# A change to a kernel

A Trainium2 kernel in Tile. Each change is traced through the code before it is run; then its result is given, and at the end why.

## The inputs

From the reference program:

~~~python
D_MODEL = 1024
BATCH = 1
SEQ = 256
DEPTH = 1
CHUNK = 64
N_MEM = 256
EPS = 1e-6
SB_HEADS = 8
SB_HEAD_DIM = 64
SB_WIDTH = SB_HEADS * SB_HEAD_DIM
SB_Q_BLOCK = 128
GDN_HEADS = 4
GDN_HEAD_DIM = 128
GDN_WIDTH = GDN_HEADS * GDN_HEAD_DIM
CONV_WIDTH = 4
X_HEADS = 4
X_HEAD_DIM = D_MODEL // X_HEADS
PEER_HEADS = 8
PEER_KEYS = 128
PEER_EXPERTS = PEER_KEYS * PEER_KEYS
PEER_TOPK = 16
PEER_QDIM = 256
PEER_TOKEN_BLOCK = 128
IN_SPLIT_SIZES = (SB_WIDTH, SB_WIDTH, SB_WIDTH, GDN_WIDTH, GDN_WIDTH, GDN_WIDTH, GDN_WIDTH,
                  GDN_HEADS, GDN_HEADS, D_MODEL, D_MODEL)
IN_COLS = 3 * SB_WIDTH + 4 * GDN_WIDTH + 2 * GDN_HEADS + 2 * D_MODEL
GLA_HEADS = 4
GLA_DK = 128
GLA_DV = 128
GLA_LOWRANK = 16
GLA_TAU = 16.0
GLA_QK = GLA_HEADS * GLA_DK
GLA_V = GLA_HEADS * GLA_DV
SGU_GROUPS = 4
SGU_GROUP_DIM = 128
SGU_BLOCK = 128
SGU_W = SGU_GROUPS * SGU_GROUP_DIM
PEER_DKEY = 256
PEER_NKEYS = 128
PEER_EXPERTS_2 = PEER_NKEYS * PEER_NKEYS
def setup_inputs(seed=0):
    out = dict(first_inputs(seed))
    for name, value in second_inputs(seed + 1).items():
        if name != "x":
            out[name + "_2"] = value
    return out
def setup_inputs(seed=0):
    import zlib
    import numpy as np
    out = dict(_drawn_inputs(seed))
    spreads = {}
    factors = {'g_cross': 3.327,
     'g_mem': 2.79,
     'gla_norm_g_2': 67.424,
     'sgu_ln_g_2': 154.462,
     'sgu_ln_b_2': 156.218,
     'sgu_b_2': 74.261,
     'g_peer': 3.065,
     'norm2_g_2': 21.175}
    for name, (base, spread) in spreads.items():
        noise = np.random.default_rng([zlib.crc32(name.encode()), seed]).standard_normal(out[name].shape)
        drawn = base * np.exp(spread * noise) if base else spread * noise
        out[name] = __import__('jax').numpy.asarray(drawn.astype(out[name].dtype))
    for name, factor in factors.items():
        out[name] = (out[name] * factor).astype(out[name].dtype)
    return out
~~~

## The kernel

This version passes the check below. Parts that the changes do not touch are left out, as marked.

~~~python
from itertools import islice
import numpy as np
import concourse.bass as bass
from concourse import mybir
F32 = mybir.dt.float32
F32R = mybir.dt.float32r
BF16 = mybir.dt.bfloat16
I32 = mybir.dt.int32
U32 = mybir.dt.uint32
AF = mybir.ActivationFunctionType
ALU = mybir.AluOpType
AX = mybir.AxisListType
PSUM = bass.MemoryType.PSUM
DRAM = bass.MemoryType.DRAM
T = 256
D = 1024
EPS = 1e-6
NEG = -3.0e38
SM = {}
CT = {}
MIX = set()
def _cols(w):
    k, c = w.shape
    return np.ascontiguousarray(w.reshape(k // 128, 128, c // 128, 128).transpose(2, 1, 0, 3))
def _rows(w):
    k, c = w.shape
    return np.ascontiguousarray(w.reshape(k // 256, 2, 128, c).transpose(0, 2, 1, 3))
def _vec(v):
    return np.ascontiguousarray(v.reshape(-1, 128).T)
def _rep(v):
    return np.ascontiguousarray(np.broadcast_to(v.reshape(1, -1), (128, v.size)))
def _consts():
    i = np.arange(128)
    p, f = i[:, None], i[None, :]
    same = (p // 64) == (f // 64)
    lv = lambda s, p, f: (p // (2 * s) == f // (2 * s)) & ((p // s) % 2 == 1) & ((f // s) % 2 == 0)
    out = [
        ("ident", p == f),
        ("ones", np.ones((128, 128))),
        ("rev", same & (p > f)),
        ("iota", np.broadcast_to(f, (128, 128))),
        ("chunk", np.arange(2)[None, :] == p // 64),
    ]
    mix = [
        ("ninc", -1.0 * (p >= f)),
        ("lt", p < f),
        ("nbig", -1e30 * (p >= f)),
        ("nones", -np.ones((128, 128))),
        ("cum", same & (p <= f)),
        ("incl", same & (f >= p)),
        ("lv1", lv(1, p, f)),
    ] + [(f"lt{s}", lv(s, f, p)) for s in (2, 4, 8, 16, 32)]
    res = []
    for group in (out, mix):
        n = 0
        for name, a in group:
            CT[name] = (n, a.shape[1])
            n += a.shape[1]
        res.append(np.ascontiguousarray(np.concatenate([np.asarray(a, np.float32) for _, a in group], 1)))
    MIX.update(name for name, _ in mix)
    return res
def prepare(inp):
    a = {k: np.asarray(v) for k, v in inp.items()}
    s = {k: (v[0] if k not in ("x", "mem", "g_final", "final_g_2") else v) for k, v in a.items()}
    tr = lambda x: np.ascontiguousarray(x[0].reshape(T, 8, 128).transpose(2, 1, 0))
# ... lines 66 to 121 left out
class Vec:
    def __init__(self, tiles):
        self.tiles = tiles
    def __getitem__(self, k):
        return self.tiles[k // 4][:, k % 4, :]
class Blocks:
    def __init__(self, half):
        self.half = half
    def __getitem__(self, k):
        return self.half[k // 4][:, k % 4 * 128:k % 4 * 128 + 128]
def some(*gens):
    for g in gens:
        yield from g
def drain(g):
    for _ in g:
        pass
def mix(a, b):
    credit = 0.0
    while True:
        if credit <= 0:
            v = next(b, None)
            if v is None:
                yield from a
                return
        else:
            v = next(a, None)
            if v is None:
                yield from b
                return
        credit -= v
        yield v
class Norm:
    pass
class Net:
    SPARE = 2.6, 1.2, 1.2
    AHEAD = 46
    UP = 1.9
    def __init__(self, tc, I, out, taps=None):
        self.tc, self.nc, self.I, self.out, self.taps = tc, tc.nc, I, out, taps
        self.fns, self.loaded = [], None
    def tap(self, name, ap):
        if self.taps and name in self.taps:
            self.nc.sync.dma_start(self.taps[name], ap)
    def tapv(self, name, v):
        if self.taps and name in self.taps:
            for i, t in enumerate(v.tiles):
                self.nc.sync.dma_start(self.taps[name][:, 4 * i:4 * i + 4, :], t)
    def c(self, name, n=None):
        o, w = CT[name]
        if name in MIX:
            return self.masks[o // 1024][:, o % 1024:o % 1024 + w]
        return self.const[:, o:o + (n or w)]
    def s(self, name):
        o, w = SM[name]
        return self.small[:, o:o + w]
    def big(self, name, shape=(1024,), dt=F32):
        return self.pbig.tile([128] + list(shape), dt, tag="big", name=name)
    def bigs(self, name, n, dt=F32):
        return Vec([self.big(f"{name}{i}", (4, 256), dt) for i in range(n // 4)])
    def mm(self, name="mm"):
        return self.pps.tile([128, 512], F32, tag="mm", bufs=4, name=name)
    def ac(self, name="ac"):
        return self.pps.tile([128, 512], F32, tag="ac", bufs=4, name=name)
    def sm(self, name, n, dt=F32, bufs=1):
        return self.psm.tile([128, n], dt, tag=name, bufs=bufs, name=name)
    def split(self, hi, lo, src):
        self.nc.scalar.activation(hi, src, AF.Copy)
        self.nc.vector.tensor_tensor(lo, src, hi.bitcast(F32), ALU.subtract)
    def weight(self, ap):
        raw = self.pw.tile([128, 1024], F32, tag="raw", bufs=4, name="raw")
        self.nc.sync.dma_start(raw, ap)
        wh, wl = [], []
        for i in range(2):
            wh.append(self.pw.tile([128, 512], F32R, tag="wh", bufs=4, name="wh"))
            wl.append(self.pw.tile([128, 512], F32R, tag="wl", bufs=4, name="wl"))
            self.split(wh[i], wl[i], raw[:, 512 * i:512 * i + 512])
        return Blocks(wh), Blocks(wl)
    def mm3(self, out, pairs):
        n = 3 * len(pairs)
        i = 0
        for ah, al, bh, bl in pairs:
            for l, r in ((ah, bh), (ah, bl), (al, bh)):
                self.nc.tensor.matmul(out, l, r, start=i == 0, stop=i == n - 1)
                i += 1
    def dense(self, w, n, act, use, cost=0.3):
        xh, xl = act
        for ct in range(n):
            wh, wl = self.weight(w[ct].rearrange("p k c -> p (k c)"))
            if ct % 2 == 0:
                ps = self.mm()
            o = ps[:, (ct % 2) * 256:(ct % 2) * 256 + 256]
            self.mm3(o, [(wh[k], wl[k], xh[k], xl[k]) for k in range(8)])
            if ct % 2 == 1 or ct == n - 1:
                use(ct // 2, ps if ct % 2 == 1 else ps[:, :256])
            yield -self.spare
    def dense_half(self, w, n, act, use):
        xh, xl = act
        for cp in range(n):
            wh, wl = self.weight(w[cp].rearrange("p a k c -> p (a k c)"))
            ps = self.mm()
            for a in range(2):
                self.mm3(ps[:, a * 256:a * 256 + 256],
                         [(wh[4 * a + k], wl[4 * a + k], xh[k], xl[k]) for k in range(4)])
            use(cp, ps)
            yield -self.spare
    def dense_tok(self, w, act, use):
        nc = self.nc
        xh, xl = act
        ps = [self.mm(), self.mm()]
        for q in range(4):
            wh, wl = self.weight(w[q].rearrange("p k c -> p (k c)"))
            for kk in range(2):
                k = 2 * q + kk
                mh, ml = wh.half[kk], wl.half[kk]
                for th in range(2):
                    sl = slice(th * 128, th * 128 + 128)
                    for j, (l, r) in enumerate(((xh[k][:, sl], mh), (xh[k][:, sl], ml), (xl[k][:, sl], mh))):
                        nc.tensor.matmul(ps[th], l, r, start=k == 0 and j == 0, stop=k == 7 and j == 2)
            if q == 3:
                for th in range(2):
                    use(th, ps[th])
            yield -self.spare
    def rsqrt(self, y, v, name):
        nc, ts, tt = self.nc, self.nc.vector.tensor_scalar, self.nc.vector.tensor_tensor
        n = v.shape[-1]
        i, a, w = self.sm("rqi", 16, I32)[:, :n], self.sm("rqa", 16)[:, :n], self.sm("rqw", 16)[:, :n]
        ts(i, v.bitcast(I32), 1, None, ALU.arith_shift_right)
        ts(y.bitcast(I32), i, -1.0, float(0x5f3759df), ALU.mult, ALU.add)
        ts(w, v, -0.5, None, ALU.mult)
        for _ in range(3):
            tt(a, y, y, ALU.mult)
            tt(a, a, w, ALU.mult)
            nc.vector.scalar_tensor_tensor(y, a, 1.5, y, ALU.add, ALU.mult)
    def spread(self, cols, n, out=None):
        nc = self.nc
        dg = self.big("dg", (8, 128))
        nc.vector.tensor_tensor(dg[:, 0:n, :], self.c("ident").unsqueeze(1).broadcast_to([128, n, 128]),
                                cols.unsqueeze(2).broadcast_to([128, n, 128]), ALU.mult)
        res = []
        for b in range(0, n, 4):
            m = min(4, n - b)
            ps = self.ac("spread")
            nc.tensor.matmul(ps[:, 0:m * 128], self.c("ones"), dg[:, b:b + m, :], start=True, stop=True)
            res.append(ps)
        return res
    def norm(self, x, g, name, stats=True):
        nc = self.nc
        N = Norm()
        N.act = Vec([]), Vec([])
        for i in range(2):
            N.act[0].tiles.append(self.big(f"{name}h{i}", (4, 256), F32R))
            N.act[1].tiles.append(self.big(f"{name}l{i}", (4, 256), F32R))
        for k in range(8):
            h, l, gk = N.act[0][k], N.act[1][k], g[:, k:k + 1]
            if k % 2 == 0:
                nc.scalar.activation(h, x[k], AF.Copy, scale=gk)
            else:
                nc.vector.tensor_scalar(h, x[k], gk, None, ALU.mult)
            nc.vector.scalar_tensor_tensor(l, x[k], gk, h.bitcast(F32), ALU.mult, ALU.subtract)
        if not stats:
            return N
        ss = self.ac("ss")
        sqs = []
        for b in range(2):
            sq = self.big("sq", (4, 256))
            sqs.append(sq)
            for k in range(0, 4, 2):
                nc.scalar.activation(sq[:, k:k + 2, :], x.pair(4 * b + k), AF.Square)
        for th in range(2):
            for k in range(8):
                nc.tensor.matmul(ss[:, th:th + 1], sqs[k // 4][:, k % 4, 128 * th:128 * th + 128],
                                 self.c("ones", 1), start=k == 0, stop=k == 7)
        v = self.sm("nv", 2)
        nc.vector.tensor_scalar(v, ss[:, 0:2], 1.0 / D, EPS, ALU.mult, ALU.add)
        N.rc = self.sm("rc", 2, bufs=3)
        self.rsqrt(N.rc, v, name)
        self.rows(N, name)
        return N
    def rows(self, N, name):
        N.rb = self.sm("rb", 256, bufs=3)
        self.nc.scalar.activation(N.rb, self.spread(N.rc, 2)[0][:, 0:256], AF.Copy)
    def copies(self, v, N, scale=1.0):
        def use(cp, ps):
            dst = v.tiles[cp // 2][:, 2 * (cp % 2):2 * (cp % 2) + 2, :]
            self.scaled(dst, ps, N, scale)
        return use
    def scaled(self, dst, ps, N, scale=1.0, n=2):
        src = ps.rearrange("p (a t) -> p a t", a=n)
        rb = N.rb.unsqueeze(1).broadcast_to([128, n, 256])
        if scale == 1.0:
            self.nc.vector.tensor_tensor(dst, src, rb, ALU.mult)
        else:
            self.nc.vector.scalar_tensor_tensor(dst, src, scale, rb, ALU.mult, ALU.mult)
    def act(self, y, name="xn"):
        h, l = [], []
        for i, t in enumerate(y.tiles):
            h.append(self.big(f"{name}h{i}", (4, 256), F32R))
            l.append(self.big(f"{name}l{i}", (4, 256), F32R))
            for k in range(0, 4, 2):
                self.split(h[i][:, k:k + 2, :], l[i][:, k:k + 2, :], t[:, k:k + 2, :])
        return Vec(h), Vec(l)
    def tables(self, which):
        nc = self.nc
        ld = mybir.InstLoadActFuncSet(name=nc.get_next_instruction_name(), act_func_set_id=which,
                                      engine=mybir.EngineType.Activation)
        nc.scalar.add_instruction(ld)
        for i in self.fns:
            self.after(ld, i)
        self.fns, self.loaded = [], ld
    def after(self, x, y):
        self.tc.add_manual_dep(x, y.name, mybir.DependencyInfo(mybir.DependencyClass.NoSync,
                                                               mybir.DependencyReason.DATA), reason="tables")
    def fn(self, *args, **kw):
        i = self.nc.scalar.activation(*args, **kw).ins
        if self.loaded is not None:
            self.after(i, self.loaded)
        self.fns.append(i)
    def sb_attention(self, qk, v, o):
        nc = self.nc
        W = 384
        es, sps = [], []
        def scores(ps, h, more):
            r = slice(64 * (h % 2), 64 * (h % 2) + 64)
            q, k = qk[h // 2][r, :], qk[4 + h // 2][r, :]
            nc.tensor.matmul(ps[:, 0:256], k[:, 0:128], q, start=True, stop=not more)
            if more:
                more(0)
            nc.tensor.matmul(ps[:, 256:384], k[:, 128:256], q[:, 128:256], start=True, stop=not more)
            if more:
                more(1)
# ... lines 352 to 374 left out
            def more(kc):
                if kc == 0:
                    nc.tensor.matmul(ps[:, 0:256], self.c("ninc"), sp[:, 0:256], start=False, stop=False)
                    nc.tensor.matmul(ps[:, 128:256], self.c("nones"), sp[:, 256:384], start=False, stop=False)
                    nc.tensor.matmul(ps[:, 0:128], self.c("ident"), self.c("nbig"), start=False, stop=True)
                else:
                    nc.tensor.matmul(ps[:, 256:384], self.c("ninc"), sp[:, 256:384], start=False, stop=False)
                    nc.tensor.matmul(ps[:, 256:384], self.c("ident"), self.c("nbig"), start=False, stop=True)
# ... lines 383 to 394 left out
    def gdn(self, pads, zT, ba, out, ready):
# ... lines 396 to 433 left out
        ps = self.ac("gc")
# ... lines 435 to 442 left out
        yield 1.0
        bc8 = lambda x: x.unsqueeze(1).broadcast_to([128, 8, 128])
        col8 = lambda x: x.unsqueeze(2).broadcast_to([128, 8, 128])
        pk = lambda x, p: x[p // 2][:, 128 * (p % 2):128 * (p % 2) + 128]
        ss = self.ac("l2")
        for i, x in enumerate((k, q)):
            sq = self.big("l2sq", (4, 256))
            nc.scalar.activation(sq, x.tiles[0], AF.Square)
            for p in range(8):
                nc.tensor.matmul(ss[:, i * 8 + p:i * 8 + p + 1], sq[:, p // 2, 128 * (p % 2):128 * (p % 2) + 128],
                                 self.c("ones", 1), start=True, stop=True)
        lv = self.sm("l2v", 16)
        ts(lv, ss[:, 0:16], EPS, None, ALU.add)
        lr = self.sm("l2r", 16)
        self.rsqrt(lr, lv, "l2")
        rq = self.sm("rq", 8)
        ts(rq, lr[:, 8:16], 128.0 ** -0.5, None, ALU.mult)
        for b, rk in enumerate(self.spread(lr[:, 0:8], 8)):
            kv = k.tiles[0][:, 2 * b:2 * b + 2, :].rearrange("p k t -> p (k t)")
            tt(kv, kv, rk, ALU.mult)
        yield 3.6
        g1 = self.big("g1", (8, 128))
# ... lines 465 to 468 left out
        for b in range(2):
            sl = slice(4 * b, 4 * b + 4)
            rg = self.ac("rg")
            nc.tensor.matmul(rg, self.c("ones"), g1[:, sl, :], start=True, stop=True)
            self.fn(eg[:, sl, :], rg, AF.Exp)
            tt(dt[:, sl, :], rg.rearrange("p (j t) -> p j t", j=4),
# ... lines 475 to 484 left out
        A = self.big("A", (8, 128))
# ... lines 486 to 499 left out
        vb, kb, kd = (self.big(n, (8, 128)) for n in ("vb", "kb", "kd"))
# ... lines 501 to 508 left out
        for s in (2, 4, 8, 16, 32):
            X = self.big("X", (8, 128))
# ... lines 511 to 560 left out
        S = self.big("state", (4, 128))
        vn = self.big("vnew", (4, 128))
        for n in range(4):
            th, hf = n // 2, n % 2
            R = slice(64 * hf, 64 * hf + 64)
# ... lines 566 to 583 left out
            if n < 3:
# ... lines 585 to 587 left out
                for h in range(4):
                    if n == 0:
                        nc.vector.tensor_copy(S[:, h, :], pS[:, h * 128:h * 128 + 128])
                    else:
                        nc.vector.scalar_tensor_tensor(S[:, h, :], S[:, h, :],
                                                       eg[:, pc(h), 64 * hf + 63:64 * hf + 64],
                                                       pS[:, h * 128:h * 128 + 128], ALU.mult, ALU.add)
                yield 1.0
        nc.vector.tensor_scalar(zT.tiles[0], zT.tiles[0], self.s("gdn_norm_g"), None, ALU.mult)
        yield from self.head_norm(out, zT, rq)
    def head_norm(self, o, z, rq=None):
        nc = self.nc
        tt, ts = nc.vector.tensor_tensor, nc.vector.tensor_scalar
        sq = self.big("hsq", (4, 256))
        nc.scalar.activation(sq, o.tiles[0], AF.Square)
        ss = self.ac("hss")
        for p in range(8):
            nc.tensor.matmul(ss[:, p:p + 1], sq[:, p // 2, 128 * (p % 2):128 * (p % 2) + 128], self.c("ones", 1),
                             start=True, stop=True)
        v, r = self.sm("hnv", 8), self.sm("hnr", 8)
        if rq is None:
            ts(v, ss[:, 0:8], 1.0 / 128, EPS, ALU.mult, ALU.add)
        else:
            tt(v, rq, rq, ALU.mult)
            tt(v, v, ss[:, 0:8], ALU.mult)
            ts(v, v, 1.0 / 128, EPS, ALU.mult, ALU.add)
        self.rsqrt(r, v, "hn")
        if rq is not None:
            tt(r, r, rq, ALU.mult)
        tt(z.tiles[0], z.tiles[0], o.tiles[0], ALU.mult)
        for b, rb in enumerate(self.spread(r, 8)):
            tt(o.tiles[0][:, 2 * b:2 * b + 2, :], z.tiles[0][:, 2 * b:2 * b + 2, :],
               rb.rearrange("p (a t) -> p a t", a=2), ALU.mult)
        yield 4.5
    def branches(self, gates, wa, oa, wb, ob, wout):
        nc = self.nc
        stt = nc.vector.scalar_tensor_tensor
        for t in gates.tiles:
            self.fn(t, t, AF.Tanh, scale=0.5)
        half = lambda cp: (cp // 2, slice(2 * (cp % 2), 2 * (cp % 2) + 2))
        flat = lambda x: x.rearrange("p a t -> p (a t)")
        m = Vec([self.big(f"mgh{i}", (4, 256), F32R) for i in range(2)]), \
            Vec([self.big(f"mgl{i}", (4, 256), F32R) for i in range(2)])
        def use_a(cp, ps):
            i, sl = half(cp)
            d = flat(gates.tiles[i][:, sl, :])
            stt(d, d, 1.0, ps, ALU.add, ALU.mult)
        def use_b(cp, ps):
            i, sl = half(cp)
            d = flat(gates.tiles[2 + i][:, sl, :])
            stt(d, d, 1.0, ps, ALU.add, ALU.mult)
            nc.vector.tensor_tensor(d, d, flat(gates.tiles[i][:, sl, :]), ALU.add)
            hi, lo = flat(m[0].tiles[i][:, sl, :]), flat(m[1].tiles[i][:, sl, :])
            nc.scalar.activation(hi, d, AF.Copy, scale=0.5)
            stt(lo, d, 0.5, hi.bitcast(F32), ALU.mult, ALU.subtract)
        drain(self.dense_half(wa, 4, self.act(oa, "oa"), use_a))
        drain(self.dense_half(wb, 4, self.act(ob, "ob"), use_b))
        drain(self.dense(wout, 8, m, self.add_x))
    def add_x(self, cp, ps):
        d = self.x[:, 2 * cp:2 * cp + 2, :].rearrange("p a t -> p (a t)")
        self.nc.vector.tensor_tensor(d, d, ps, ALU.add)
    def mixer1(self):
        nc, I = self.nc, self.I
        self.tables(SILU)
        self.spare = self.SPARE[0]
        N = self.norm(self.X, self.s("g_mix"), "xn")
        xn = N.act
        pads = [self.big(f"pad{i}", (3, 259)) for i in range(4)]
        for p in pads:
            nc.gpsimd.memset(p[:, :, 0:3], 0.0)
        zT = self.bigs("zT", 4)
        order = (4, 5, 6, 7, 0, 1, 2, 3, 8, 9, 10, 11)
        def use_g(cp, ps):
            for a in range(2):
                ct = order[2 * cp + a]
                nc.vector.tensor_tensor(pads[ct // 3][:, ct % 3, 3:259], ps[:, a * 256:a * 256 + 256], N.rb, ALU.mult)
        wg = I["w_g"]
        wba = self.sm("wba", 64)
        nc.sync.dma_start(wba, I["w_ba"].rearrange("p k c -> p (k c)"))
        bh, bl = self.sm("wbh", 64, F32R), self.sm("wbl", 64, F32R)
        self.split(bh, bl, wba)
        drain(self.dense([wg[c] for c in order], 12, xn, use_g))
        ps = self.mm()
        for th in range(2):
            sl = slice(th * 128, th * 128 + 128)
            self.mm3(ps[:, th * 8:th * 8 + 8],
                     [(xn[0][k][:, sl], xn[1][k][:, sl], bh[:, k * 8:k * 8 + 8], bl[:, k * 8:k * 8 + 8])
                      for k in range(8)])
        ba = self.sm("ba", 16).rearrange("p (c n) -> p c n", c=2)
        nc.vector.tensor_tensor(ba, ps[:, 0:16].rearrange("p (c n) -> p c n", c=2),
                                N.rc.unsqueeze(2).broadcast_to([128, 2, 8]), ALU.mult)
        og = self.bigs("og", 4)
        gates = self.bigs("gate", 16)
        osb = self.bigs("osb", 4)
        kv = {}
        ready = []
        def fill():
            yield from self.dense(wg[12:16], 4, xn, self.copies(zT, N))
            self.fn(zT.tiles[0], zT.tiles[0], AF.Silu)
            ready.append(True)
            qk = self.bigs("qk", 8)
            yield from self.dense(I["w_qk"][0:4], 4, xn, self.copies(Vec(qk.tiles[:1]), N, 0.125))
            yield from self.dense(I["w_qk"][4:8], 4, xn, self.copies(Vec(qk.tiles[1:]), N))
            vs = self.big("sbv", (2, 512))
            yield from self.dense_tok(I["w_v"], xn, lambda th, ps: nc.scalar.activation(
                vs[:, th, :], ps, AF.Copy, scale=N.rc[:, th:th + 1]))
            yield from mix(self.sb_attention(qk, [vs[:, 0, :], vs[:, 1, :]], osb),
                           some(self.memory(kv), self.dense(I["w_gate"], 16, xn, self.copies(gates, N))))
        drain(mix(self.gdn(pads, zT, ba, og, ready), fill()))
        self.tapv("og", og)
        self.tapv("osb", osb)
        self.tables(EXP_TANH)
        self.branches(gates, I["w_sbu"], osb, I["w_gdu"], og, I["w_mix"])
        self.tap("x1", self.x)
        return kv
    def memory(self, kv):
        nc, I = self.nc, self.I
        m = self.bigs("mem", 8)
        for i, t in enumerate(m.tiles):
            nc.sync.dma_start(t, I["memT"][:, 4 * i:4 * i + 4, :])
        N = self.norm(Rows(m), self.s("g_mem"), "mn")
        yield 6.0
        kv["k"] = kT = self.bigs("ckT", 8)
        yield from self.dense(I["w_ck"], 8, N.act, self.copies(kT, N))
        kv["v"] = v = [self.big(f"cvv{i}", (2, 512)) for i in range(2)]
        for c in range(2):
            yield from self.dense_tok(I["w_cv"][c], N.act, lambda mc, ps: nc.scalar.activation(
                v[c][:, mc, :], ps, AF.Copy, scale=N.rc[:, mc:mc + 1]))
    def cross(self, kT, v):
        nc, I = self.nc, self.I
        N = self.norm(self.X, self.s("g_cross"), "hn")
        q = self.bigs("cxq", 8)
        oo = Vec([self.big(f"coh{i}", (4, 256), F32R) for i in range(2)]), \
            Vec([self.big(f"col{i}", (4, 256), F32R) for i in range(2)])
        def head(h):
            ps = self.ac("cs")
            for th in range(2):
                for kk in range(2):
                    nc.tensor.matmul(ps[:, th * 256:th * 256 + 256], q[2 * h + kk][:, th * 128:th * 128 + 128],
                                     kT[2 * h + kk], start=kk == 0, stop=kk == 1)
            st = self.sm("cst", 6, bufs=2)
            nc.vector.tensor_reduce(st[:, 0:2], ps.rearrange("p (c m) -> p c m", c=2), AX.X, ALU.max)
            nc.vector.tensor_scalar(st[:, 0:2], st[:, 0:2], -1.0, None, ALU.mult)
            p = self.big("cp", (2, 256))
            for th in range(2):
                self.fn(p[:, th, :], ps[:, th * 256:th * 256 + 256], AF.Exp, bias=st[:, th:th + 1],
                                     accum_out=st[:, 2 + th:3 + th])
            nc.vector.reciprocal(st[:, 4:6], st[:, 2:4])
            nc.vector.tensor_tensor(p, p, st[:, 4:6].unsqueeze(2).broadcast_to([128, 2, 256]), ALU.mult)
            pt = self.ac("cpt")
            for th in range(2):
                for mc in range(2):
                    nc.tensor.transpose(pt[:, mc * 256 + th * 128:mc * 256 + th * 128 + 128],
                                        p[:, th, mc * 128:mc * 128 + 128], self.c("ident"))
            pT = self.big("pT", (2, 256))
            nc.scalar.activation(pT.rearrange("p a t -> p (a t)"), pt, AF.Copy)
            po = self.ac("cpo")
            for dc in range(2):
                c0 = h * 256 + dc * 128
                for mc in range(2):
                    nc.tensor.matmul(po[:, dc * 256:dc * 256 + 256], v[c0 // 512][:, mc, c0 % 512:c0 % 512 + 128],
                                     pT[:, mc, :], start=mc == 0, stop=mc == 1)
            fl = lambda x: x.tiles[h // 2][:, 2 * (h % 2):2 * (h % 2) + 2, :].rearrange("p a t -> p (a t)")
            self.split(fl(oo[0]), fl(oo[1]), po)
        cq = self.copies(q, N, 1.0 / 16)
        def use(cp, ps):
            cq(cp, ps)
            head(cp)
        drain(self.dense(I["w_cq"], 8, N.act, use))
        drain(self.dense(I["w_co"], 8, oo, self.add_x))
        self.tap("x2", self.x)
    RUNS = [(0, 1, 16), (1, 1, 8), (2, 1, 5), (3, 1, 4), (4, 1, 3), (5, 3, 2), (8, 8, 1)]
    NC = 50
    def peer(self, g, wpq, sub, shared, u, v, gelu):
        nc, tc = self.nc, self.tc
        tt, ts = nc.vector.tensor_tensor, nc.vector.tensor_scalar
        N = self.norm(self.X, g, "pn")
        self.spare = self.SPARE[1]
        xn = Vec([self.big(f"pxh{i}", (4, 256), F32R) for i in range(2)]), \
            Vec([self.big(f"pxl{i}", (4, 256), F32R) for i in range(2)])
        subs = [self.big(f"sub{i}") for i in range(1 if shared else 2)]
        for i, t in enumerate(subs):
            w = min(1024, sub.shape[1])
            nc.sync.dma_start(t[:, :w], sub[:, 1024 * i:1024 * i + w])
        if shared:
            key = lambda h, p: subs[0][:, p * 128:p * 128 + 128]
        else:
            key = lambda h, p: subs[h // 4][:, (h % 4 * 2 + p) * 128:(h % 4 * 2 + p) * 128 + 128]
        st = {(hq, th): self.big(f"S{hq}{th}", (8, 128)) for hq in range(2) for th in range(2)}
        work = [self.big(f"work{i}") for i in range(2)]
        def use_q(cp, ps):
            h = cp
            qf = self.big("pq", (512,))
            self.scaled(qf.rearrange("p (a t) -> p a t", a=2), ps, N)
# ... lines 782 to 793 left out
        def route(hq, th):
            S = st[hq, th]
# ... lines 796 to 870 left out
        gd = self.pdram.tile([16, 128, 128, 16], F32, tag="gd", name="gd")
        def gates():
            for t0 in range(0, T, 4):
                if t0 % 16 == 0:
# ... lines 875 to 911 left out
        def normalized():
            for k in range(8):
                gk = g[:, k:k + 1]
                y = self.sm("pny", 256, bufs=2)
                nc.vector.scalar_tensor_tensor(y, self.X[k], gk, N.rb, ALU.mult, ALU.mult)
                self.split(xn[0][k], xn[1][k], y)
                yield 0.7
        def chain():
            yield from normalized()
            yield from route(0, 0)
            yield from route(0, 1)
            yield from dq
            yield from route(1, 0)
            yield from route(1, 1)
            yield from gates()
# ... lines 927 to 930 left out
        xt = [self.big(f"xt{i}", (1024,)) for i in range(2)]
        for th in range(2):
# ... lines 933 to 938 left out
        acc = [[self.ac("acc") for _ in range(2)] for _ in range(2)]
        gt = {}
        ops = {}
        def fetch(i0):
            for th in range(2):
                gt[i0, th] = self.big("gt", (8, 8, 16))
                nc.sync.dma_start(gt[i0, th], gd[8 * th:8 * th + 8, :, i0:i0 + 8, :].rearrange("g j i t -> j g i t"))
# ... lines 946 to 976 left out
    def between(self, acc, xt):
        nc = self.nc
        tt, ts = nc.vector.tensor_tensor, nc.vector.tensor_scalar
        gg = self.sm("gg", 8)
        tt(gg, self.s("g_final"), self.s("norm1_g_2"), ALU.mult)
        gf = self.big("gfin")
        nc.sync.dma_start(gf, self.I["gfin"][0:1, :].broadcast_to([128, 1024]))
        for th in range(2):
            for dh in range(2):
                sl = slice(512 * dh, 512 * dh + 512)
                tt(xt[th][:, sl], xt[th][:, sl], acc[th][dh], ALU.add)
        for cp in range(4):
            pt = self.mm("pot")
            for a in range(2):
                for th in range(2):
                    c = cp * 2 + a
                    nc.tensor.transpose(pt[:, a * 256 + th * 128:a * 256 + th * 128 + 128],
                                        xt[th][:, c * 128:c * 128 + 128], self.c("ident"))
            d = self.x[:, 2 * cp:2 * cp + 2, :].rearrange("p a t -> p (a t)")
            if cp % 2:
                nc.vector.tensor_copy(d, pt)
            else:
                nc.scalar.activation(d, pt, AF.Copy)
        N = self.norm(self.X, gg, "xn", stats=False)
        v, r1, r2 = self.sm("bv4", 4), self.sm("br1", 2), self.sm("br2", 2)
        for th in range(2):
            y = self.big("bty")
            nc.scalar.activation(y, xt[th], AF.Square, accum_out=v[:, th:th + 1])
            tt(xt[th], xt[th], gf, ALU.mult)
            y = self.big("bty")
            nc.scalar.activation(y, xt[th], AF.Square, accum_out=v[:, 2 + th:3 + th])
        ts(v[:, 0:2], v[:, 0:2], 1.0 / D, EPS, ALU.mult, ALU.add)
        self.rsqrt(r1, v[:, 0:2], "b1")
        w = self.sm("bw", 2)
        tt(w, r1, r1, ALU.mult)
        tt(w, w, v[:, 2:4], ALU.mult)
        ts(w, w, 1.0 / D, EPS, ALU.mult, ALU.add)
        self.rsqrt(r2, w, "b2")
        N.rc = self.sm("rc", 2, bufs=3)
        tt(N.rc, r1, r2, ALU.mult)
        self.rows(N, "xn")
        R = Norm()
        R.rc = r1
        self.rows(R, "b1")
        N.later = lambda: [nc.vector.scalar_tensor_tensor(self.X[k], self.X[k], self.s("g_final")[:, k:k + 1], R.rb,
                                                          ALU.mult, ALU.mult) for k in range(8)]
        return N
    def finish(self, acc, xt):
        nc = self.nc
        tt, ts = nc.vector.tensor_tensor, nc.vector.tensor_scalar
        gf = self.big("gfin")
        nc.sync.dma_start(gf, self.I["gfin"][1:2, :].broadcast_to([128, 1024]))
        for th in range(2):
            v, r = self.sm("fv", 3, bufs=2), self.sm("fr", 1, bufs=2)
            for dh in range(2):
                sl = slice(512 * dh, 512 * dh + 512)
                tt(xt[th][:, sl], xt[th][:, sl], acc[th][dh], ALU.add)
                y = self.big("bty", (512,))
                nc.scalar.activation(y, xt[th][:, sl], AF.Square, accum_out=v[:, dh:dh + 1])
            tt(v[:, 2:3], v[:, 0:1], v[:, 1:2], ALU.add)
            ts(v[:, 2:3], v[:, 2:3], 1.0 / D, EPS, ALU.mult, ALU.add)
            self.rsqrt(r, v[:, 2:3], "fin")
            for dh in range(2):
                sl = slice(512 * dh, 512 * dh + 512)
                nc.vector.scalar_tensor_tensor(xt[th][:, sl], xt[th][:, sl], r, gf[:, sl], ALU.mult, ALU.mult)
                nc.sync.dma_start(self.out[128 * th:128 * th + 128, sl], xt[th][:, sl])
    def mixer2(self, N):
        nc, I = self.nc, self.I
# ... lines 1045 to 1058 left out
        qT, rT, ya, yb = (self.bigs(n, 4) for n in ("gq", "rT", "ya", "yb"))
        ks, vs, sv = (self.big(n, (2, 512)) for n in ("gk", "gv", "sv"))
        gates = self.bigs("gate2", 16)
        tok = lambda dst, f=AF.Copy: lambda th, ps: (nc.scalar.activation if f == AF.Copy else self.fn)(
            dst[:, th, :], ps, f, scale=N.rc[:, th:th + 1])
        drain(self.dense(I["w2_a"], 1, n1, lambda cp, ps: tt(al[0:16], ps[0:16, 0:256], N.rb[0:16], ALU.mult)))
        G = AF.Gelu_apprx_tanh
        L, e = self.big("la", (2, 512)), self.big("lb", (2, 512))
        dec = self.sm("dec", 16)
        ready = []
        def decay():
            self.tables(EXP_LN)
            pl = [self.ac("pl") for _ in range(2)]
            for th in range(2):
                nc.tensor.matmul(pl[th], al[0:16, th * 128:th * 128 + 128], a2, start=True, stop=False)
                nc.tensor.matmul(pl[th], one, row[:, 0:512], start=False, stop=True)
                nc.scalar.activation(e[:, th, :], pl[th], AF.Abs)
            self.fn(e, e, AF.Exp, scale=-1.0)
            self.fn(e, e, AF.Ln, bias=1.0)
            for th in range(2):
                nc.vector.scalar_tensor_tensor(L[:, th, :], pl[th], 0.0, e[:, th, :], ALU.min, ALU.subtract)
                ps = self.ac("prev")
                nc.tensor.matmul(ps, self.c("rev"), L[:, th, :], start=True, stop=True)
                self.fn(e[:, th, :], ps, AF.Exp, scale=1.0 / 16)
                yield 0.6
            pd = self.ac("pd")
            for th in range(2):
                for h in range(4):
                    c = (th * 4 + h) * 2
                    nc.tensor.matmul(pd[:, c:c + 2], L[:, th, h * 128:h * 128 + 128], self.c("chunk"),
                                     start=True, stop=True)
            self.fn(dec, pd[:, 0:16], AF.Exp, scale=1.0 / 16)
            yield 0.1
        def gla():
            tt(ks, ks, e, ALU.mult)
            yield 1.1
            S = None
            for n in range(4):
                th, hf = n // 2, n % 2
                R = slice(64 * hf, 64 * hf + 64)
                pk = self.ac("pkv")
                for h in range(4):
                    cs = slice(h * 128, h * 128 + 128)
                    nc.tensor.matmul(pk[:, cs], ks[R, th, cs], vs[R, th, cs], start=True, stop=True)
                Sn = self.big("gstate", (4, 128))
                if n == 0:
                    nc.vector.tensor_copy(Sn, pk.rearrange("p (h v) -> p h v", h=4))
                else:
                    for h in range(4):
                        c = (th * 4 + h) * 2 + hf
                        nc.vector.scalar_tensor_tensor(Sn[:, h, :], S[:, h, :], dec[:, c:c + 1],
                                                       pk[:, h * 128:h * 128 + 128], ALU.mult, ALU.add)
                S = Sn
                po = self.ac("glo")
                for h in range(4):
                    nc.tensor.matmul(po[:, h * 64:h * 64 + 64], S[:, h, :], qT[h][:, n * 64:n * 64 + 64],
                                     start=True, stop=True)
                nc.scalar.activation(ya.tiles[0].rearrange("p h (n c) -> p h n c", n=4)[:, :, n, :],
                                     po[:, 0:256].rearrange("p (h c) -> p h c", h=4), AF.Copy)
                yield 1.0
            while not ready:
                yield 1.0
            for h in range(4):
                nc.vector.tensor_scalar(rT[h], rT[h], self.s("gla_norm_g_2")[:, h:h + 1], 0.5, ALU.mult, ALU.mult)
            yield 1.2
            yield from self.head_norm(ya, rT)
# ... lines 1125 to 1146 left out
        drain(mix(decay(), some(self.dense_tok(I["w2_k"], n1, tok(ks)), self.dense_tok(I["w2_v"], n1, tok(vs)),
                                self.dense(I["w2_q"], 4, n1, self.copies(qT, N, 128.0 ** -0.5)))))
        self.tables(GELU_TANH)
        def fill():
            yield from self.dense(I["w2_r"], 4, n1, self.copies(rT, N))
            th = self.big("rth", (4, 256))
            self.fn(th, rT.tiles[0], AF.Tanh, scale=0.5)
            nc.vector.scalar_tensor_tensor(rT.tiles[0], th, 1.0, rT.tiles[0], ALU.add, ALU.mult)
            ready.append(True)
            yield 1.1
            yield from self.dense_tok(I["w2_sv"], n1, tok(sv, G))
            yield from self.dense(I["w2_su"], 4, n1, self.copies(yb, N))
            self.fn(yb.tiles[0], yb.tiles[0], G)
            N.later()
            yield 2.8
            yield from mix(sgu(), self.dense(I["w2_gate"], 16, n1, self.copies(gates, N)))
        drain(mix(gla(), fill()))
        self.loaded = None
        self.tapv("ya", ya)
        self.tapv("yb", yb)
        self.tap("x3", self.x)
        self.branches(gates, I["w2_ba"], ya, I["w2_bb"], yb, I["w2_out"])
        self.tap("x4", self.x)
    def run(self, upto=99):
        tc, nc, I = self.tc, self.nc, self.I
        from contextlib import ExitStack
        with ExitStack() as es:
            keep = es.enter_context(tc.tile_pool(name="keep", bufs=1))
            self.pw = es.enter_context(tc.tile_pool(name="w", bufs=2))
            self.psm = es.enter_context(tc.tile_pool(name="sm", bufs=1))
            self.pbig = es.enter_context(tc.tile_pool(name="big", bufs=NBIG))
            self.pps = es.enter_context(tc.tile_pool(name="ps", bufs=4, space=PSUM))
            self.pdram = es.enter_context(tc.tile_pool(name="dr", bufs=2, space=DRAM))
            self.x = keep.tile([128, 8, 256], F32, name="x")
            self.small = keep.tile([128, I["small"].shape[1]], F32, name="small")
            self.const = keep.tile([128, I["const"].shape[1]], F32, name="const")
            nc.scalar.dma_start(self.small, I["small"])
            for b in range(2):
                nc.sync.dma_start(self.x[:, 4 * b:4 * b + 4, :], I["xT"][:, 4 * b:4 * b + 4, :])
            nc.scalar.dma_start(self.const, I["const"])
            self.X = Rows(self.x)
            self.iota4 = self.sm("iota4", 512, BF16).rearrange("p (i t) -> p i t", t=4)
            nc.vector.tensor_copy(self.iota4, self.c("iota").unsqueeze(2).broadcast_to([128, 128, 4]))
            self.masks = [self.big("masks0"), self.big("masks1", (512,))]
            nc.scalar.dma_start(self.masks[0], I["masks"][:, 0:1024])
            nc.scalar.dma_start(self.masks[1], I["masks"][:, 1024:])
            kv = self.mixer1()
            if upto < 2:
                return
            self.cross(kv["k"], kv["v"])
            if upto < 3:
                return
            acc, xt = self.peer(self.s("g_peer"), I["w_pq"], I["sub1"], False, I["u1"], I["v1"], AF.Gelu)
            N = self.between(acc, xt)
            if upto < 4:
                return
            self.mixer2(N)
            if upto < 5:
                return
            self.finish(*self.peer(self.s("norm2_g_2"), I["w2_pq"], I["sub2"], True, I["u2"], I["v2"],
                                   AF.Gelu_apprx_tanh))
class Rows:
    def __init__(self, x):
        self.x = x
    def __getitem__(self, k):
        return self.x[k] if isinstance(self.x, Vec) else self.x[:, k, :]
    def pair(self, k):
        return self.x.tiles[k // 4][:, k % 4:k % 4 + 2, :] if isinstance(self.x, Vec) else self.x[:, k:k + 2, :]
NBIG = 37
EXP_TANH, EXP_LN, GELU_TANH, SILU = 0, 6, 11, 18
def kernel(**inputs):
    import concourse.bacc as bacc
    import concourse.tile as tile
    from concourse.bass_utils import run_bass_kernel_spmd
    arrays = prepare(inputs)
    nc = bacc.Bacc("TRN2", target_bir_lowering=False, num_devices=1)
    I = {n: nc.dram_tensor(f"in_{n}_dram", a.shape, mybir.dt.from_np(a.dtype), kind="ExternalInput").ap()
         for n, a in arrays.items()}
    out = nc.dram_tensor("out_0_dram", (T, D), F32, kind="ExternalOutput").ap()
    with tile.TileContext(nc) as tc:
        Net(tc, I, out).run()
    r = run_bass_kernel_spmd(nc, [{f"in_{n}_dram": a for n, a in arrays.items()}], core_ids=[0])
    return np.asarray(r.results[0]["out_0_dram"]).reshape(1, T, D)
~~~

## The check

Each version is built for the chip and then run in the instruction-level simulator with its race detector on. The run must end, and the outputs must be finite and agree with the reference within bounds. A version can fail by a data race, a semaphore race, a deadlock, NaN or inf, wrong values, a read of memory that it has not written, or a refusal by the build. The simulator fills memory that was never written with NaN and refuses most reads of bytes that still belong to an earlier tile. Tile gives a tile its slot at its first write; tiles of one tag take their slots in the order in which the code first writes them, while other ready work may be reordered; a deadlock over slots is found when the kernel is built.

## Change 1, to the kernel above

~~~diff
--- before.py
+++ after.py
@@ -39,7 +39,8 @@
         ("ones", np.ones((128, 128))),
         ("rev", same & (p > f)),
         ("iota", np.broadcast_to(f, (128, 128))),
-        ("chunk", np.arange(2)[None, :] == p // 64),
+        ("pick", np.broadcast_to(np.arange(143)[None, :] == 15, (128, 143))),
+        ("chunk", (np.arange(142)[None, :] - 14 == p // 64)),
     ]
     mix = [
         ("ninc", -1.0 * (p >= f)),
@@ -151,7 +152,14 @@
         credit -= v
         yield v
 class Norm:
-    pass
+    def __init__(self, make):
+        self.make = make
+    def __getattr__(self, name):
+        if name not in ("rc", "rb"):
+            raise AttributeError(name)
+        make, self.make = self.make, None
+        make(self)
+        return self.__dict__[name]
 class Net:
     SPARE = 2.6, 1.2, 1.2
     AHEAD = 46
@@ -264,39 +272,51 @@
             nc.tensor.matmul(ps[:, 0:m * 128], self.c("ones"), dg[:, b:b + m, :], start=True, stop=True)
             res.append(ps)
         return res
-    def norm(self, x, g, name, stats=True):
-        nc = self.nc
-        N = Norm()
+    def begin(self, x, g, name, stats=True):
+        def make(N):
+            y = N.work[:, 512:768]
+            self.nc.vector.tensor_tensor(y, N.sq[:, 0:256], N.sq[:, 256:512], ALU.add)
+            ss = self.ac("ss")
+            for th in range(2):
+                self.colsum(ss, th, 2, y[:, 128 * th:128 * th + 128])
+            v = self.sm("nv", 2)
+            self.nc.vector.tensor_scalar(v, ss[:, 0:2], 1.0 / D, EPS, ALU.mult, ALU.add)
+            N.rc = self.sm("rc", 2, bufs=3)
+            self.rsqrt(N.rc, v, name)
+            self.rows(N, name)
+        N = Norm(make)
+        N.x, N.g, N.sq, N.stats = x, g, None, stats
+        N.work = self.big(f"{name}w") if stats else None
         N.act = Vec([]), Vec([])
         for i in range(2):
             N.act[0].tiles.append(self.big(f"{name}h{i}", (4, 256), F32R))
             N.act[1].tiles.append(self.big(f"{name}l{i}", (4, 256), F32R))
-        for k in range(8):
-            h, l, gk = N.act[0][k], N.act[1][k], g[:, k:k + 1]
+        return N
+    def feed(self, N, cp):
+        nc, x = self.nc, N.x
+        for k in (2 * cp, 2 * cp + 1):
+            h, l, gk = N.act[0][k], N.act[1][k], N.g[:, k:k + 1]
             if k % 2 == 0:
                 nc.scalar.activation(h, x[k], AF.Copy, scale=gk)
             else:
                 nc.vector.tensor_scalar(h, x[k], gk, None, ALU.mult)
             nc.vector.scalar_tensor_tensor(l, x[k], gk, h.bitcast(F32), ALU.mult, ALU.subtract)
-        if not stats:
-            return N
-        ss = self.ac("ss")
-        sqs = []
-        for b in range(2):
-            sq = self.big("sq", (4, 256))
-            sqs.append(sq)
-            for k in range(0, 4, 2):
-                nc.scalar.activation(sq[:, k:k + 2, :], x.pair(4 * b + k), AF.Square)
-        for th in range(2):
-            for k in range(8):
-                nc.tensor.matmul(ss[:, th:th + 1], sqs[k // 4][:, k % 4, 128 * th:128 * th + 128],
-                                 self.c("ones", 1), start=k == 0, stop=k == 7)
-        v = self.sm("nv", 2)
-        nc.vector.tensor_scalar(v, ss[:, 0:2], 1.0 / D, EPS, ALU.mult, ALU.add)
-        N.rc = self.sm("rc", 2, bufs=3)
-        self.rsqrt(N.rc, v, name)
-        self.rows(N, name)
+        if N.stats:
+            sq = N.work[:, 512:1024]
+            nc.scalar.activation(sq.rearrange("p (a t) -> p a t", a=2), x.pair(2 * cp), AF.Square)
+            if N.sq is None:
+                N.sq = N.work[:, 0:512]
+                nc.vector.tensor_copy(N.sq, sq)
+            else:
+                nc.vector.tensor_tensor(N.sq, N.sq, sq, ALU.add)
+    def norm(self, x, g, name, stats=True):
+        N = self.begin(x, g, name, stats)
+        for cp in range(4):
+            self.feed(N, cp)
         return N
+    def colsum(self, ps, c, n, x):
+        o, w = CT["pick"]
+        self.nc.tensor.matmul(ps[:, 0:128], x, self.const[:, o + 15 - c:o + 143 - c], start=c == 0, stop=c == n - 1)
     def rows(self, N, name):
         N.rb = self.sm("rb", 256, bufs=3)
         self.nc.scalar.activation(N.rb, self.spread(N.rc, 2)[0][:, 0:256], AF.Copy)
@@ -449,8 +469,7 @@
             sq = self.big("l2sq", (4, 256))
             nc.scalar.activation(sq, x.tiles[0], AF.Square)
             for p in range(8):
-                nc.tensor.matmul(ss[:, i * 8 + p:i * 8 + p + 1], sq[:, p // 2, 128 * (p % 2):128 * (p % 2) + 128],
-                                 self.c("ones", 1), start=True, stop=True)
+                self.colsum(ss, i * 8 + p, 16, sq[:, p // 2, 128 * (p % 2):128 * (p % 2) + 128])
         lv = self.sm("l2v", 16)
         ts(lv, ss[:, 0:16], EPS, None, ALU.add)
         lr = self.sm("l2r", 16)
@@ -602,8 +621,7 @@
         nc.scalar.activation(sq, o.tiles[0], AF.Square)
         ss = self.ac("hss")
         for p in range(8):
-            nc.tensor.matmul(ss[:, p:p + 1], sq[:, p // 2, 128 * (p % 2):128 * (p % 2) + 128], self.c("ones", 1),
-                             start=True, stop=True)
+            self.colsum(ss, p, 8, sq[:, p // 2, 128 * (p % 2):128 * (p % 2) + 128])
         v, r = self.sm("hnv", 8), self.sm("hnr", 8)
         if rq is None:
             ts(v, ss[:, 0:8], 1.0 / 128, EPS, ALU.mult, ALU.add)
@@ -619,7 +637,7 @@
             tt(o.tiles[0][:, 2 * b:2 * b + 2, :], z.tiles[0][:, 2 * b:2 * b + 2, :],
                rb.rearrange("p (a t) -> p a t", a=2), ALU.mult)
         yield 4.5
-    def branches(self, gates, wa, oa, wb, ob, wout):
+    def branches(self, gates, wa, oa, wb, ob, wout, N):
         nc = self.nc
         stt = nc.vector.scalar_tensor_tensor
         for t in gates.tiles:
@@ -642,10 +660,13 @@
             stt(lo, d, 0.5, hi.bitcast(F32), ALU.mult, ALU.subtract)
         drain(self.dense_half(wa, 4, self.act(oa, "oa"), use_a))
         drain(self.dense_half(wb, 4, self.act(ob, "ob"), use_b))
-        drain(self.dense(wout, 8, m, self.add_x))
-    def add_x(self, cp, ps):
-        d = self.x[:, 2 * cp:2 * cp + 2, :].rearrange("p a t -> p (a t)")
-        self.nc.vector.tensor_tensor(d, d, ps, ALU.add)
+        drain(self.dense(wout, 8, m, self.add_x(N)))
+    def add_x(self, N):
+        def use(cp, ps):
+            d = self.x[:, 2 * cp:2 * cp + 2, :].rearrange("p a t -> p (a t)")
+            self.nc.vector.tensor_tensor(d, d, ps, ALU.add)
+            self.feed(N, cp)
+        return use
     def mixer1(self):
         nc, I = self.nc, self.I
         self.tables(SILU)
@@ -697,9 +718,10 @@
         self.tapv("og", og)
         self.tapv("osb", osb)
         self.tables(EXP_TANH)
-        self.branches(gates, I["w_sbu"], osb, I["w_gdu"], og, I["w_mix"])
+        N = self.begin(self.X, self.s("g_cross"), "hn")
+        self.branches(gates, I["w_sbu"], osb, I["w_gdu"], og, I["w_mix"], N)
         self.tap("x1", self.x)
-        return kv
+        return N, kv
     def memory(self, kv):
         nc, I = self.nc, self.I
         m = self.bigs("mem", 8)
@@ -713,9 +735,8 @@
         for c in range(2):
             yield from self.dense_tok(I["w_cv"][c], N.act, lambda mc, ps: nc.scalar.activation(
                 v[c][:, mc, :], ps, AF.Copy, scale=N.rc[:, mc:mc + 1]))
-    def cross(self, kT, v):
+    def cross(self, N, kT, v):
         nc, I = self.nc, self.I
-        N = self.norm(self.X, self.s("g_cross"), "hn")
         q = self.bigs("cxq", 8)
         oo = Vec([self.big(f"coh{i}", (4, 256), F32R) for i in range(2)]), \
             Vec([self.big(f"col{i}", (4, 256), F32R) for i in range(2)])
@@ -754,14 +775,15 @@
             cq(cp, ps)
             head(cp)
         drain(self.dense(I["w_cq"], 8, N.act, use))
-        drain(self.dense(I["w_co"], 8, oo, self.add_x))
+        N = self.begin(self.X, self.s("g_peer"), "pn")
+        drain(self.dense(I["w_co"], 8, oo, self.add_x(N)))
         self.tap("x2", self.x)
+        return N
     RUNS = [(0, 1, 16), (1, 1, 8), (2, 1, 5), (3, 1, 4), (4, 1, 3), (5, 3, 2), (8, 8, 1)]
     NC = 50
-    def peer(self, g, wpq, sub, shared, u, v, gelu):
+    def peer(self, N, g, wpq, sub, shared, u, v, gelu):
         nc, tc = self.nc, self.tc
         tt, ts = nc.vector.tensor_tensor, nc.vector.tensor_scalar
-        N = self.norm(self.X, g, "pn")
         self.spare = self.SPARE[1]
         xn = Vec([self.big(f"pxh{i}", (4, 256), F32R) for i in range(2)]), \
             Vec([self.big(f"pxl{i}", (4, 256), F32R) for i in range(2)])
@@ -1015,7 +1037,7 @@
         N.rc = self.sm("rc", 2, bufs=3)
         tt(N.rc, r1, r2, ALU.mult)
         self.rows(N, "xn")
-        R = Norm()
+        R = Norm(None)
         R.rc = r1
         self.rows(R, "b1")
         N.later = lambda: [nc.vector.scalar_tensor_tensor(self.X[k], self.X[k], self.s("g_final")[:, k:k + 1], R.rb,
@@ -1082,11 +1104,12 @@
                 self.fn(e[:, th, :], ps, AF.Exp, scale=1.0 / 16)
                 yield 0.6
             pd = self.ac("pd")
+            co = CT["chunk"][0]
             for th in range(2):
                 for h in range(4):
                     c = (th * 4 + h) * 2
-                    nc.tensor.matmul(pd[:, c:c + 2], L[:, th, h * 128:h * 128 + 128], self.c("chunk"),
-                                     start=True, stop=True)
+                    nc.tensor.matmul(pd[:, 0:128], L[:, th, h * 128:h * 128 + 128],
+                                     self.const[:, co + 14 - c:co + 142 - c], start=c == 0, stop=c == 14)
             self.fn(dec, pd[:, 0:16], AF.Exp, scale=1.0 / 16)
             yield 0.1
         def gla():
@@ -1165,8 +1188,10 @@
         self.tapv("ya", ya)
         self.tapv("yb", yb)
         self.tap("x3", self.x)
-        self.branches(gates, I["w2_ba"], ya, I["w2_bb"], yb, I["w2_out"])
+        N = self.begin(self.X, self.s("norm2_g_2"), "pn")
+        self.branches(gates, I["w2_ba"], ya, I["w2_bb"], yb, I["w2_out"], N)
         self.tap("x4", self.x)
+        return N
     def run(self, upto=99):
         tc, nc, I = self.tc, self.nc, self.I
         from contextlib import ExitStack
@@ -1190,20 +1215,20 @@
             self.masks = [self.big("masks0"), self.big("masks1", (512,))]
             nc.scalar.dma_start(self.masks[0], I["masks"][:, 0:1024])
             nc.scalar.dma_start(self.masks[1], I["masks"][:, 1024:])
-            kv = self.mixer1()
+            N, kv = self.mixer1()
             if upto < 2:
                 return
-            self.cross(kv["k"], kv["v"])
+            N = self.cross(N, kv["k"], kv["v"])
             if upto < 3:
                 return
-            acc, xt = self.peer(self.s("g_peer"), I["w_pq"], I["sub1"], False, I["u1"], I["v1"], AF.Gelu)
+            acc, xt = self.peer(N, self.s("g_peer"), I["w_pq"], I["sub1"], False, I["u1"], I["v1"], AF.Gelu)
             N = self.between(acc, xt)
             if upto < 4:
                 return
-            self.mixer2(N)
+            N = self.mixer2(N)
             if upto < 5:
                 return
-            self.finish(*self.peer(self.s("norm2_g_2"), I["w2_pq"], I["sub2"], True, I["u2"], I["v2"],
+            self.finish(*self.peer(N, self.s("norm2_g_2"), I["w2_pq"], I["sub2"], True, I["u2"], I["v2"],
                                    AF.Gelu_apprx_tanh))
 class Rows:
     def __init__(self, x):
@@ -1212,7 +1237,7 @@
         return self.x[k] if isinstance(self.x, Vec) else self.x[:, k, :]
     def pair(self, k):
         return self.x.tiles[k // 4][:, k % 4:k % 4 + 2, :] if isinstance(self.x, Vec) else self.x[:, k:k + 2, :]
-NBIG = 37
+NBIG = 36
 EXP_TANH, EXP_LN, GELU_TANH, SILU = 0, 6, 11, 18
 def kernel(**inputs):
     import concourse.bacc as bacc
~~~

### Trace

1. Hunks in order.
 - `_consts`: adds "pick" (143 columns) and widens "chunk" from 2 to 142 columns.
 - `Norm`: gains a lazy `make`, called on the first read of `rc` or `rb`.
 - `norm` splits into `begin`, `feed` and `make`. One "big" tile `N.work` replaces two "sq" tiles, and "ac", "nv", "rc" and "rb" allocations move to the first read.
 - `colsum`: a 128-column matmul into `ps[:, 0:128]`.
 - `gdn` and `head_norm`: column sums go through `colsum`, in one "ac" tile each.
 - `branches` and `add_x`: take N and feed it after each x block.
 - `mixer1`, `cross`, `peer`, `mixer2` and `run`: hand N along.
 - `between`: `R = Norm(None)`.
 - `decay`: eight accumulating matmuls into `pd[:, 0:128]`.
 - `NBIG`: 37 to 36.

2. Constants. `CT[name] = (n, a.shape[1])` gives offsets ident 0, ones 128, rev 256, iota 384, pick 512 and chunk 655, with total width 797. The old width was 514, so const grows by 283*4 = 1132 bytes per partition while one "big" slot of 1024*4 = 4096 bytes goes. SBUF use falls by 2964 bytes before padding. The tile takes its width from `I["const"].shape[1]` and is loaded whole. No space fault follows.

3. Pick indices. The slice is `o + 15 - c:o + 143 - c`. For c = 0, local columns 15..142 put the one at output column 0. For c = 7, columns 8..135 put it at 7. For c = 15, columns 0..127 put it at 15. All lie within 143. `x` is stationary [128, 128], so the output is `ps[t, j] = sum_p x[p, t] * (j == c)`, the token-by-column layout of the old code. Both operands are fp32 in SBUF and the output is 128 fp32 in one PSUM bank.

4. Does accumulation leave stale or lost columns? The first call has `start=c == 0` and covers all 128 columns; each later one adds zero outside its own column. The Trainium skill's PSUM page says a first matmul clears the bank's written bits and overwrites, and later ones accumulate where the bits are set. Only one group is opened in each tile, where the old code opened one per column. For `gdn`, c = i*8+p runs 0..15 with n = 16. For `head_norm` it runs 0..7 with n = 8; for `make`, 0..1 with n = 2. Each ends with stop on the last trip. Readers take `ss[:, 0:16]`, `[:, 0:8]` and `[:, 0:2]`, all written.

5. The zero products need finite inputs: the summed values are squares of finite activations, or `L` from log-sigmoid, so no 0*inf arises on these lines.

6. `decay`. Chunk holds `(col - 14) == p // 64`. The slice `co+14-c:co+142-c` gives `j - c == p // 64`, so half 0 lands in column c and half 1 in c+1. For c = 0 the local range is 14..141; for c = 6 (th 0, h 3), 8..135; for c = 14 (th 1, h 3), 0..127. Start is at c = 0 and stop at c = 14, which is the last pair of the loop. `pd[:, 0:16]` holds what the old code held. The printed lines contain no other `c("chunk")`, which would now be 142 wide; part of `gdn` is left out, but the only printed use is replaced.

7. `feed` values. For cp = 0 the square fills `N.work[:, 512:1024]`, then `tensor_copy` writes `N.work[:, 0:512]`. For cp = 1, 2, 3 the square overwrites the upper half after its earlier reader, and `N.sq` gains it. After cp = 3, `N.sq[:, 0:256]` sums even k and `[256:512]` odd k. `make` adds both into columns 512..767 and sums partitions, giving all 1024 terms before `1.0 / D`. Is the upper half overwritten early? Read and write are of the same tile, so Tile orders ACT against VectorE in both directions. Nothing is read unwritten: the copy precedes the first add.

8. Does `pair(2 * cp)` match `feed`'s k? For `Rows(self.x)` it is `x[:, k:k+2, :]`; for the memory Vec, k = 2 gives tile 0 rows 2..3 and k = 4 gives tile 1 rows 0..1. They match. In `add_x(N)`, block cp of x is updated before `self.feed(N, cp)`, and `dense(wout, 8, ...)` calls `use` with cp = 0..3, once each. All eight `h` and `l` blocks are thus written before the next `dense` reads them.

9. Lazy attributes. Could `make` recurse or be called as None? It sets `N.rc`, then `rows` sets `N.rb` before reading it, so neither access re-enters `__getattr__`. `self.make` is cleared first, but both names exist afterwards. In `between`, `stats=False` leaves work None, `feed` skips squares, and `N.rc` is assigned before `self.rows(N, "xn")`. `R.rc = r1` likewise precedes `rows`. `N.sq`, `N.stats`, `N.work` and `N.x` are set in `begin`.

10. Rebinding of N under closures. `mixer1` rebinds N after `drain(mix(self.gdn(...), fill()))`, so `use_g`, `fill` and the `vs` lambda have already run. `mixer2` rebinds after `drain(mix(gla(), fill()))`, so `N.later()` has used the old object. `cross` rebinds after the w_cq drain; `cq` captured its N as a parameter. No stale N is used.

11. Can x change between `feed` and `make`? `make` reads only `N.work`, not x. From branches to `cross`, and from w_co to `peer`, the last feed follows the last add. `N.later()` rescales X before the w2_out adds, as the residual needs.

12. "ac" slots, four of them. In `make`, `ss` is last read by the tensor_scalar into `v`, before `spread` takes its own tile, so one is live at a time. In `cross` it runs inside `cq` before `head(cp)` takes any. In `mixer1` it runs in `use_g` before gdn starts. In `memory` it moves from before `yield 6.0` to the first `use` of w_ck, beside whatever sb_attention and gdn hold then; those lines are partly left out. It needs one slot at a time, as the old norm did. Tags "nv", "rqi", "rqa" and "rqw" have bufs=1, but `make` has no yield inside, so no other generator cuts in.

13. "big" slots, now 36. The old memory norm needed h, l (4) and sq (2) together; the new one needs 4 and one work tile, then "dg" in `spread`. Work's last reader is `colsum`, ahead of dg. So memory's demand at the norm falls by one while the pool shrinks by one, but work lives on into the first w_ck pair. In `branches` the printed live set during wout is m 4, kT and v 4, hn 5, far below 36. In `peer`, pn 5, px 4, sub 2, st 4 and work 2 make 17 named in the printed lines, plus later tiles and those of the left-out lines. The unseen gdn temporaries overlapping memory prevent an exact peak for `mixer1`; no printed line forms a cycle there. `begin` takes no slot itself, since the first write is in `feed`.

14. "rc" and "rb" with bufs=3: first writes run mixer1, memory, cross, peer, between and then the second `peer`, as before. At most two normalizations are live in the mixer1 mix, and N and R in `between`.

15. Tables: `feed` uses Copy and Square, which the passing code already ran untied to the manual loads; the new place is under EXP_TANH and after GELU_TANH. The skill's ScalarE page lists cheap functions as filler in every set and does not name Square there, but `between` and `head_norm` already use Square under the GELU sets, and `mixer1`'s norm under SILU. In `cross`, Square under EXP_TANH was run by the old norm.

16. Weighing. Layouts, sums, lazy order and closures all close. The riskiest new access is the lazy `make` reading `N.work` late, closed by cp = 0's `tensor_copy` preceding every read and by `make` running whole. What remains is a slot deadlock in `mixer1` from `NBIG = 36` with unseen gdn temporaries, possible but unsupported by printed lines. The forecast is a pass.

Verdict before the run: it passes the check (chance of passing: 77 in 100).

### Result

The version passed the check.

## Why change 1 passed

A near version was refused by the build:

~~~text
ValueError: Not enough space for pool "big" with 148 kb per partition, max_allocated=0 in MemoryType.SB. There was 140.5625 kb per partition left
  Pool allocated at kernel.py:1201
  line 1251, in kernel: Net(tc, I, out).run()
  line 1197, in run: with ExitStack() as es:
~~~

From that version to this one:

~~~diff
--- before.py
+++ after.py
@@ -275,5 +275,5 @@
     def begin(self, x, g, name, stats=True):
         def make(N):
-            y = self.sm("nsq", 256)
+            y = N.work[:, 512:768]
             self.nc.vector.tensor_tensor(y, N.sq[:, 0:256], N.sq[:, 256:512], ALU.add)
             ss = self.ac("ss")
@@ -287,4 +287,5 @@
         N = Norm(make)
         N.x, N.g, N.sq, N.stats = x, g, None, stats
+        N.work = self.big(f"{name}w") if stats else None
         N.act = Vec([]), Vec([])
         for i in range(2):
@@ -302,8 +303,8 @@
             nc.vector.scalar_tensor_tensor(l, x[k], gk, h.bitcast(F32), ALU.mult, ALU.subtract)
         if N.stats:
-            sq = self.sm("sq", 512, bufs=2)
+            sq = N.work[:, 512:1024]
             nc.scalar.activation(sq.rearrange("p (a t) -> p a t", a=2), x.pair(2 * cp), AF.Square)
             if N.sq is None:
-                N.sq = self.sm("sqs", 512)
+                N.sq = N.work[:, 0:512]
                 nc.vector.tensor_copy(N.sq, sq)
             else:
@@ -1237,5 +1238,5 @@
     def pair(self, k):
         return self.x.tiles[k // 4][:, k % 4:k % 4 + 2, :] if isinstance(self.x, Vec) else self.x[:, k:k + 2, :]
-NBIG = 37
+NBIG = 36
 EXP_TANH, EXP_LN, GELU_TANH, SILU = 0, 6, 11, 18
 def kernel(**inputs):
~~~

The place most likely to break was SBUF space. The deciding rule comes from the message: pool "big" must fit in what remains per partition, and it is sized `NBIG` slots of `[128] + [1024]` F32, 4096 bytes each.

The near version asked for 37 × 4 = 148 KiB and had 140.5625 KiB left, short by 7.4375 KiB. Its three extra `sm` tags cost `nsq` 256 × 4 = 1024, `sq` 512 × 4 × 2 = 4096 and `sqs` 512 × 4 = 2048 bytes: 7168 bytes, or 7 KiB.

Moving them into columns of `N.work`, a "big" tile, leaves about 147.5625 KiB. That is still 448 bytes under 148, so `NBIG = 36` is needed too: 144 KiB fits with about 3.56 KiB over. Neither edit alone suffices by this sum: 36 slots with the old tags need 144 against 140.5625 (not run).

In the kernel before the change, "pick" and the wider "chunk" were absent: 283 × 4 = 1132 bytes less, likely enough for 37 slots.

The scratch also stays correct in its new home: `nc.vector.tensor_copy(N.sq, sq)` writes columns 0..511 before any add, and `make` uses 512..767 only after the last feed. One fewer slot caused no deadlock, as the build passed.

On a chip. No chip run of this version is shown, and a pass in the simulator leaves that open.

The trace in hindsight. Step 2 decided it: the 1132 bytes added and 4096 removed give the 2964 it states, and the fit follows because the earlier kernel fitted. Steps 3, 4 and 6 recount correctly for `pick` and `chunk`.

Step 11 is false in "`make` reads only `N.work`": through `colsum` and `spread` it also reads `self.const`. Its point, that x is not read, stands.

Step 13's peak in `mixer1` rested on left-out lines; the pass settles that 36 slots build. Step 15's claim about `between` under a GELU set rests on left-out `peer` lines, and step 5's finite inputs partly on a guess; the pass settles the second only in the simulator, and it does not show which set was loaded in `between`.

To carry over. When a change adds constants or scratch tags to a kernel whose SBUF is nearly full, total the added bytes per partition, buffers included, against the slots given up, and check that the reused tile's columns are written before they are read.
